# A change to a kernel

A Trainium2 kernel in raw Bass. Each change is traced through the code before it is run; then its result is given, and at the end why.

## The inputs

From the reference program:

~~~python
D_MODEL = 1024
BATCH = 1
SEQ = 512
DEPTH = 1
DEC_BATCH = 1
DEC_SEQ = 512
PAST_LEN = 128
GRID_W = 64
ROPE_THETA = 10000.0
Q_BLOCK = 128
RMS_EPS = 1e-6
GQA_HEADS = 8
GQA_KV_HEADS = 2
GQA_HEAD_DIM = 64
MLA_HEADS = 8
MLA_Q_LORA = 256
MLA_KV_LORA = 128
MLA_NOPE = 64
MLA_ROPE = 32
MLA_V = 64
D_GQA_OUT = GQA_HEADS * GQA_HEAD_DIM
D_MLA_OUT = MLA_HEADS * MLA_V
D_MIX = D_GQA_OUT + D_MLA_OUT
IN_SPLITS = (
    GQA_HEADS * GQA_HEAD_DIM,
    GQA_KV_HEADS * GQA_HEAD_DIM,
    GQA_KV_HEADS * GQA_HEAD_DIM,
    MLA_Q_LORA,
    MLA_KV_LORA,
    MLA_ROPE,
)
D_IN = sum(IN_SPLITS)
N_EXPERTS = 16
CAPACITY_FACTOR = 2
D_FF_EXPERT = 1024
kernel_name = "hybrid_gqa_mla_ec_moe_encoder"
_drawn_inputs = setup_inputs
def setup_inputs(seed: int = 0) -> dict:
    key = jax.random.key(seed)
    ks = jax.random.split(key, 24)
    f32 = jnp.float32
    def nrm(k, shape, fan_in):
        return jax.random.normal(k, shape, f32) * (fan_in ** -0.5)
    def gain(k, n):
        return 1.0 + 0.02 * jax.random.normal(k, (n,), f32)
    return {
        'x_prompt': jax.random.normal(ks[0], (BATCH, SEQ, D_MODEL), f32),
        'x_sample': jax.random.normal(ks[1], (DEC_BATCH, DEC_SEQ, D_MODEL), f32),
        'norm_attn': gain(ks[2], D_MODEL),
        'w_in': nrm(ks[3], (D_MODEL, D_IN), D_MODEL),
        'gqa_q_norm': gain(ks[4], GQA_HEAD_DIM),
        'gqa_k_norm': gain(ks[5], GQA_HEAD_DIM),
        'mla_q_a_norm': gain(ks[6], MLA_Q_LORA),
        'mla_w_uq': nrm(ks[7], (MLA_Q_LORA, MLA_HEADS * (MLA_NOPE + MLA_ROPE)), MLA_Q_LORA),
        'mla_q_nope_norm': gain(ks[8], MLA_NOPE),
        'mla_q_pe_norm': gain(ks[9], MLA_ROPE),
        'mla_kv_a_norm': gain(ks[10], MLA_KV_LORA),
        'mla_w_ukv': nrm(ks[11], (MLA_KV_LORA, MLA_HEADS * (MLA_NOPE + MLA_V)), MLA_KV_LORA),
        'mla_k_nope_norm': gain(ks[12], MLA_NOPE),
        'mla_k_pe_norm': gain(ks[13], MLA_ROPE),
        'out_norm_a': gain(ks[14], D_GQA_OUT),
        'out_norm_b': gain(ks[15], D_MLA_OUT),
        'w_o': nrm(ks[16], (D_MIX, D_MODEL), D_MIX),
        'norm_ffn': gain(ks[17], D_MODEL),
        'w_router': nrm(ks[18], (D_MODEL, N_EXPERTS), D_MODEL),
        'w_gate': nrm(ks[19], (N_EXPERTS, D_MODEL, D_FF_EXPERT), D_MODEL),
        'w_up': nrm(ks[20], (N_EXPERTS, D_MODEL, D_FF_EXPERT), D_MODEL),
        'w_down': nrm(ks[21], (N_EXPERTS, D_FF_EXPERT, D_MODEL), D_FF_EXPERT),
    }
def setup_inputs(seed=0):
    import zlib
    import numpy as np
    out = dict(_drawn_inputs(seed))
    spreads = {}
    factors = {'gqa_q_norm': 4.338,
     'gqa_k_norm': 3.893,
     'mla_q_a_norm': 3.763,
     'mla_q_nope_norm': 4.543,
     'mla_q_pe_norm': 6.606,
     'mla_k_nope_norm': 4.623,
     'mla_k_pe_norm': 7.026,
     'out_norm_a': 4.165,
     'out_norm_b': 4.308,
     'norm_ffn': 4.272}
    for name, (base, spread) in spreads.items():
        noise = np.random.default_rng([zlib.crc32(name.encode()), seed]).standard_normal(out[name].shape)
        drawn = base * np.exp(spread * noise) if base else spread * noise
        out[name] = __import__('jax').numpy.asarray(drawn.astype(out[name].dtype))
    for name, factor in factors.items():
        out[name] = (out[name] * factor).astype(out[name].dtype)
    return out
~~~

## The kernel

This version passes the check below. Parts that the changes do not touch are left out, as marked.

~~~python
from contextlib import ExitStack
import numpy as np
import concourse.bass as bass
from concourse import mybir
F32 = mybir.dt.float32
F32R = mybir.dt.float32r
U32 = mybir.dt.uint32
ALU = mybir.AluOpType
ACT = mybir.ActivationFunctionType
AX = mybir.AxisListType
P = 128
BANK = 512
EPS = 1e-6
SETS, SEQ, D = 2, 512, 1024
GRID_W, ROPE_THETA = 64, 10000.0
TS = SEQ // P
T = SETS * TS
KD = D // P
QH, KVH, HD = 8, 2, 64
MH, Q_LORA, KV_LORA, NOPE, PE_D, VD = 8, 256, 128, 64, 32, 64
QK = NOPE + PE_D
C_K = QH * HD
C_V = C_K + KVH * HD
C_CQ = C_V + KVH * HD
C_CKV = C_CQ + Q_LORA
C_KPE = C_CKV + KV_LORA
D_IN = C_KPE + PE_D
UQ = MH * QK
UKV = MH * (NOPE + VD)
KB = NOPE + PE_D + VD
HEADS = QH + MH
GROUP = QH // KVH
EXPERTS, FF = 16, 1024
CAP = 2 * SEQ // EXPERTS
CK = 4
CHUNK = CK * BANK
CHUNKS = 12
RING = 6
G_ATTN, G_QA, G_KVA, G_OUT, G_QN, G_KN, G_ROWS = 0, 8, 10, 11, 19, 20, 21
TAB = 2 * (HD + PE_D)
STATS = QH + KVH + 3
def rotary_tables():
    out = []
    for rot in (HD, PE_D):
        half = rot // 2
        inv = (ROPE_THETA ** (-np.arange(0, half, 2, dtype=np.float32) / half)).astype(np.float32)
        row = np.repeat(np.arange(SEQ // GRID_W, dtype=np.float32), GRID_W)
        col = np.tile(np.arange(GRID_W, dtype=np.float32), SEQ // GRID_W)
        r, c = row[:, None] * inv[None, :], col[:, None] * inv[None, :]
        angle = np.concatenate([r, r, c, c], axis=-1)
        sign = np.repeat(np.array([-1, 1, -1, 1], np.float32), rot // 4)
        out += [np.cos(angle), np.sin(angle) * sign]
    return np.concatenate(out, axis=1).astype(np.float32)
def inverse_counts():
    a = [1 / HD] * (QH + KVH) + [1 / Q_LORA, 1 / KV_LORA, 1 / PE_D] + [1 / NOPE] * MH + [1 / PE_D] * MH
    return np.tile(np.array(a, np.float32), (P, 1))
class Phase:
    def __init__(self, nc, suffix):
        self.nc, self.suffix, self.sems = nc, suffix, []
    def __enter__(self):
        return self
    def sem(self, name):
        self.sems.append(self.nc.alloc_semaphore(f"{name}_{self.suffix}"))
        return self.sems[-1]
    def __exit__(self, *failure):
        if failure[0] is None:
            self.nc.clear_and_free_semaphores(self.sems)
            self.nc.all_engine_barrier()
class Steps:
    def __init__(self, engine, sem):
        self.engine, self.sem, self.n = engine, sem, 0
    def did(self, instruction):
        instruction.then_inc(self.sem, 1)
        self.n += 1
    def wait(self):
        self.engine.wait_ge(self.sem, self.n)
def build(nc, a, out):
    x_dram = a["x"].rearrange("(t p) d -> t p d", p=P)
    out_rows = out.rearrange("(t p) d -> t p d", p=P)
    o_dram = nc.dram_tensor("attention_out", [T * P, D], F32).ap()
    o_rows = o_dram.rearrange("(t p) d -> t p d", p=P)
    h2_dram = nc.dram_tensor("h2", [T * P, D], F32).ap()
    h2_rows = h2_dram.rearrange("(t p) d -> t p d", p=P)
    with ExitStack() as ctx:
        sb = lambda name, shape, dt=F32: ctx.enter_context(nc.sbuf_tensor(name, shape, dt))
        ps = ctx.enter_context(nc.psum_tensor("ps", [P, 8, BANK], F32))
        def banks(first, n):
            return ps[:, first:first + n, :].rearrange("p b c -> p (b c)")
        k = {}
        k["ident"] = sb("ident", [P, P])
# ... lines 91 to 97 left out
        k["minus_half"] = sb("minus_half", [P, 16])
# ... lines 99 to 103 left out
        class Map:
            def __init__(self, at):
                self.at = at
            def __call__(self, name, shape, dt=F32):
                free = int(np.prod(shape[1:])) * 4
                t = nc.alloc_sbuf_tensor_at(name, shape, dt, offset=self.at)
                self.at += (free + 63) // 64 * 64
                return t
# ... lines 112 to 115 left out
        temps_at = rows.at
        stage = Map(arena)
        w_raw = stage("w_raw", [P, KD, D_IN])
        uq_raw = stage("uq_raw", [P, 2, UQ])
        ukv_raw = stage("ukv_raw", [P, UKV])
        assert stage.at <= temps_at
        tm = Map(temps_at)
        temps = {}
        temps["x"] = [tm(f"x{i}", [P, D]) for i in range(2)]
        temps["xhi"] = tm("xhi", [P, KD, P], F32R)
        temps["xlo"] = tm("xlo", [P, KD, P], F32R)
        temps["chi"] = tm("chi", [P, 3, P], F32R)
        temps["clo"] = tm("clo", [P, 3, P], F32R)
        temps["sq"] = tm("sq", [P, D_IN])
        temps["ra"] = tm("ra", [P, (QH + KVH) * HD])
        temps["gb"] = tm("gb", [P, TAB])
        temps["grow"] = tm("grow", [G_ROWS, P])
        temps["small"] = tm("small", [P, 128])
        weights_at = max(tm.at, temps_at + 33 * 1024 + 256)
        wm = Map(weights_at)
        w = {}
        w["whi"] = wm("whi", [P, KD, D_IN], F32R)
        w["wlo"] = wm("wlo", [P, KD, D_IN], F32R)
        w["uqhi"] = wm("uqhi", [P, 2, UQ], F32R)
        w["uqlo"] = wm("uqlo", [P, 2, UQ], F32R)
        w["ukvhi"] = wm("ukvhi", [P, UKV], F32R)
        w["ukvlo"] = wm("ukvlo", [P, UKV], F32R)
        end = nc.sbuf_usable_end // 64 * 64
        assert wm.at <= end, (wm.at, end)
        am = Map(temps_at)
        att = {}
        att["hi"] = [[am(f"{n}hi{i}", [P, SEQ], F32R) for i in range(2)] for n in "qk"]
        att["lo"] = [[am(f"{n}lo{i}", [P, SEQ], F32R) for i in range(2)] for n in "qk"]
        att["p"] = [am(f"prob{i}", [P, SEQ]) for i in range(2)]
        att["pthi"] = [am(f"probThi{i}", [P, TS, 2 * P], F32R) for i in range(2)]
        att["nmax"] = am("nmax", [P, HEADS * TS])
        att["sum"] = am("psum", [P, HEADS * TS])
        att["rsum"] = am("rsum", [P, HEADS * TS])
# ... lines 154 to 202 left out
        raw_loaded = [ctx.enter_context(nc.semaphore(f"raw_loaded{i}")) for i in range(RING)]
        o_stored = ctx.enter_context(nc.semaphore("o_stored"))
        wo_loaded = ctx.enter_context(nc.semaphore("wo_loaded"))
# ... lines 206 to 210 left out
def project(nc, s, a, x_dram, k, tp, w, pj, q_rows, kv_rows, w_raw, uq_raw, ukv_raw, ps, banks, o_stored):
    first = s == 0
    x, xhi, xlo, chi, clo, sq, ra, small = (tp[n] for n in ("x", "xhi", "xlo", "chi", "clo", "sq", "ra", "small"))
    ssx, rx = small[:, 0:TS], small[:, TS:2 * TS]
# ... lines 215 to 217 left out
    xt_ps = [banks(0, 1), banks(1, 1)]
# ... lines 219 to 221 left out
    with Phase(nc, s) as phase:
        sem = phase.sem
        x_loaded = [sem("x_loaded0"), sem("x_loaded1")]
# ... lines 225 to 228 left out
        ssx_done, rx_done = sem("ssx_done"), sem("rx_done")
        xt_ready, xhi_done, xlo_done = sem("xt_ready"), sem("xhi_done"), sem("xlo_done")
        proj_done, pj_done, c_normed = sem("proj_done"), sem("pj_done"), sem("c_normed")
# ... lines 232 to 234 left out
        stat_a, stat_k, stat_b = sem("stat_a"), sem("stat_k"), sem("stat_b")
        ra_done, rk_done, rb_done = sem("ra_done"), sem("rk_done"), sem("rb_done")
        vsteps, psteps = sem("vector_steps"), sem("pool_steps")
        with nc.Block() as block:
            @block.sync
            def _(sp):
                sp.dma_start(x[0][:], x_dram[TS * s]).then_inc(x_loaded[0], 16)
                if first:
                    sp.wait_ge(rows_set, 1)
# ... lines 244 to 253 left out
                for t in range(1, TS):
                    if t >= 2:
                        sp.wait_ge(xt_ready, 2 * (t - 1))
                        sp.wait_ge(ssx_done, t - 1)
                    sp.dma_start(x[t % 2][:], x_dram[TS * s + t]).then_inc(x_loaded[t % 2], 16)
            @block.gpsimd
            def _(pool):
                steps = Steps(pool, psteps)
                if first:
# ... lines 263 to 266 left out
                    for name, n in (("gqa_q_norm", HD), ("gqa_k_norm", HD), ("mla_q_pe_norm", PE_D), ("mla_k_pe_norm", PE_D)):
                        pool.dma_start(tp["gb"][:, at:at + n], a[name].partition_broadcast(P)).then_inc(tables_loaded, 16)
                        at += n
                    steps.did(pool.memset(k["minus_half"][:], -0.5))
                    steps.did(pool.memset(k["ident"][:], 0.0))
                    steps.wait()
                    pool.affine_select(out=k["ident"][:], in_=k["ident"][:], compare_op=ALU.not_equal, fill=1.0,
                                       base=0, pattern=[[-1, P]], channel_multiplier=1).then_inc(ident_ready, 1)
                    pool.wait_ge(const_loaded, 16)
                def inverse_root(dst, src, done):
                    steps.did(pool.tensor_scalar(src, src, 1.0, EPS, ALU.mult, ALU.add))
                    steps.wait()
                    pool.tensor_tensor(dst, src, k["minus_half"][:, 0:src.shape[1]], ALU.pow).then_inc(done, 1)
                def mean(src, at):
                    steps.did(pool.tensor_tensor(src, src, k["invn"][:, at:at + src.shape[1]], ALU.mult))
                    steps.wait()
                for t in range(TS + 2):
                    if t < TS:
                        pool.wait_ge(ssx_done, t + 1)
                        steps.did(pool.tensor_scalar(ssx[:, t:t + 1], ssx[:, t:t + 1], 1.0 / D, 0.0, ALU.mult, ALU.add))
                        steps.wait()
                        inverse_root(rx[:, t:t + 1], ssx[:, t:t + 1], rx_done)
                    if t >= 2:
                        pool.wait_ge(stat_k, t - 1)
                        mean(ssk, 0)
                        inverse_root(rsk, ssk, rk_done)
                        pool.wait_ge(stat_b, t - 1)
                        mean(ssb, STATS)
                        inverse_root(rsb, ssb, rb_done)
                    if t < TS:
                        pool.wait_ge(stat_a, t + 1)
                        mean(ssa, 0)
                        inverse_root(rsa, ssa, ra_done)
            @block.tensor
            def _(pe):
                if first:
                    pe.wait_ge(ident_ready, 1)
                    pe.wait_ge(gains_loaded, 7 * 16)
                    pe.transpose(ps[:, 5, 0:G_ROWS], tp["grow"][:], k["ident"][0:G_ROWS, 0:G_ROWS]).then_inc(gt_ready, 1)
                for t in range(TS + 2):
                    if t < TS:
                        pe.wait_ge(x_loaded[t % 2], 16 * (t // 2 + 1))
                        if t:
                            pe.wait_ge(xlo_done, 2 * t)
                        for b in range(2):
                            for i in range(4):
                                c = 4 * b + i
                                last = pe.transpose(xt_ps[b][:, i * P:(i + 1) * P], x[t % 2][:, c * P:(c + 1) * P], k["ident"][:])
                            last.then_inc(xt_ready, 1)
                    if t >= 2:
                        u = t - 2
                        pe.wait_ge(q_copied, u + 1)
                        if first and u == 0:
                            pe.wait_ge(wlo_done, KD + 3)
                        for n in range(2):
                            cols = slice(n * BANK, (n + 1) * BANK)
                            pe.matmul(u_ps[:, cols], chi[:, 2, :], w["ukvhi"][:, cols], start=True, stop=False)
                            pe.matmul(u_ps[:, cols], chi[:, 2, :], w["ukvlo"][:, cols], start=False, stop=False)
                            last = pe.matmul(u_ps[:, cols], clo[:, 2, :], w["ukvhi"][:, cols], start=False, stop=True)
                        last.then_inc(ukv_done, 1)
                    if t < TS:
                        if t:
                            pe.wait_ge(pj_done, 2 * t)
                        for c in range(KD):
                            pe.wait_ge(xlo_done, 2 * t + c // 4 + 1)
                            if first and t == 0:
                                pe.wait_ge(wlo_done, c + 1)
                            for lhs, rhs in ((xhi, "whi"), (xhi, "wlo"), (xlo, "whi")):
                                for lo, up in chunks:
                                    last = pe.matmul(pj_ps[:, lo:up], lhs[:, c, :], w[rhs][:, c, lo:up],
                                                     start=(c == 0 and rhs == "whi" and lhs is xhi),
                                                     stop=(c == KD - 1 and lhs is xlo))
                        last.then_inc(proj_done, 1)
                    if 1 <= t <= TS:
                        u = t - 1
                        pe.wait_ge(c_normed, u + 1)
                        if u == 0 and first:
                            pe.wait_ge(gcol_ready, 1)
                        if u:
                            pe.wait_ge(clo_done, u)
                        for i in range(3):
# ... lines 348 to 363 left out
            def _(act):
                def split_weights():
                    act.wait_ge(gcol_ready, 2)
                    for i in range(KD):
                        act.wait_ge(w_loaded[i], 16)
                        act.activation(w["whi"][:, i, :], w_raw[:, i, :], ACT.Copy,
                                       scale=k["gcol"][:, G_ATTN + i:G_ATTN + i + 1]).then_inc(whi_done, 1)
                    act.wait_ge(u_loaded, 32)
                    for i in range(2):
                        act.activation(w["uqhi"][:, i, :], uq_raw[:, i, :], ACT.Copy,
                                       scale=k["gcol"][:, G_QA + i:G_QA + i + 1]).then_inc(whi_done, 1)
                    act.activation(w["ukvhi"][:], ukv_raw[:], ACT.Copy, scale=k["gcol"][:, G_KVA:G_KVA + 1]).then_inc(whi_done, 1)
                for t in range(TS + 2):
                    if t < TS:
                        act.wait_ge(x_loaded[t % 2], 16 * (t // 2 + 1))
                        if t:
                            act.wait_ge(stat_a, t)
                            act.wait_ge(pj_done, 2 * t)
                        act.activation(sq[:, 0:D], x[t % 2][:], ACT.Square, accum_out=ssx[:, t:t + 1]).then_inc(ssx_done, 1)
                        for b in range(2):
                            act.wait_ge(xt_ready, 2 * t + b + 1)
                            if t and b == 0:
                                act.wait_ge(proj_done, t)
                            act.activation(xhi[:, 4 * b:4 * b + 4, :], xt_ps[b].rearrange("p (a c) -> p a c", a=4),
                                           ACT.Copy).then_inc(xhi_done, 1)
                        if first and t == 0:
                            split_weights()
                    if t >= 2:
                        u = t - 2
                        act.wait_ge(ukv_done, u + 1)
                        nope = u_ps.rearrange("p (h c) -> p h c", h=MH)[:, :, 0:NOPE]
                        act.activation(kv_rows[:, u, :, 0:NOPE], nope, ACT.Copy).then_inc(kn_done, 1)
                    if t < TS:
                        act.wait_ge(proj_done, t + 1)
                        act.wait_ge(rx_done, t + 1)
                        act.wait_ge(ssx_done, t + 1)
                        if t == 0:
                            if first:
                                act.wait_ge(wlo_done, KD + 3)
                            else:
                                act.wait_ge(o_stored, 16 * s)
                        act.activation(pj[:, t, :], pj_ps, ACT.Copy, scale=rx[:, t:t + 1]).then_inc(pj_done, 1)
                        act.activation(sq[:], pj_ps, ACT.Square, scale=rx[:, t:t + 1]).then_inc(pj_done, 1)
                    if 1 <= t <= TS:
                        u = t - 1
                        act.wait_ge(ct_ready, u + 1)
                        if u:
                            act.wait_ge(ukv_done, u)
                        act.activation(chi[:], c_ps.rearrange("p (a c) -> p a c", a=3), ACT.Copy).then_inc(chi_done, 1)
                        act.wait_ge(uq_done, u + 1)
                        act.activation(q_rows[:, u].rearrange("p (n h) c -> p n (h c)", n=2),
                                       ps[:, 6:8, 0:half], ACT.Copy).then_inc(q_copied, 1)
            @block.vector
            def _(dve):
                steps = Steps(dve, vsteps)
                def broadcast(col, n, m):
                    return col.unsqueeze(2).to_broadcast([P, n, m])
                def rotate(rows_ap, heads, rot, tab_ap, tmp):
                    v = rows_ap.rearrange("p h (a b q) -> p h a b q", a=2, b=2)
                    tv = tmp.rearrange("p (h a b q) -> p h a b q", h=heads, a=2, b=2)
                    sin = tab_ap[:, 1, :].rearrange("p (a b q) -> p a b q", a=2, b=2)
                    for b in range(2):
                        for i in range(2):
                            steps.did(dve.tensor_tensor(tv[:, :, i, b, :], v[:, :, i, 1 - b, :],
                                                        sin[:, i, b, :].unsqueeze(1).to_broadcast([P, heads, rot // 4]), ALU.mult))
                    steps.wait()
                    steps.did(dve.tensor_tensor(rows_ap, rows_ap, tab_ap[:, 0, :].unsqueeze(1).to_broadcast([P, heads, rot]), ALU.mult))
                    steps.wait()
                    return dve.tensor_tensor(rows_ap, rows_ap, tmp.rearrange("p (h c) -> p h c", h=heads), ALU.add)
                def split_weights():
                    for i in range(KD):
                        dve.wait_ge(whi_done, i + 1)
                        dve.scalar_tensor_tensor(out=w["wlo"][:, i, :], in0=w_raw[:, i, :], scalar=k["gcol"][:, G_ATTN + i:G_ATTN + i + 1],
                                                 in1=w["whi"][:, i, :].bitcast(F32), op0=ALU.mult, op1=ALU.subtract).then_inc(wlo_done, 1)
                    for i in range(2):
                        dve.wait_ge(whi_done, KD + 1 + i)
                        dve.scalar_tensor_tensor(out=w["uqlo"][:, i, :], in0=uq_raw[:, i, :], scalar=k["gcol"][:, G_QA + i:G_QA + i + 1],
                                                 in1=w["uqhi"][:, i, :].bitcast(F32), op0=ALU.mult, op1=ALU.subtract).then_inc(wlo_done, 1)
                    dve.wait_ge(whi_done, KD + 3)
                    dve.scalar_tensor_tensor(out=w["ukvlo"][:], in0=ukv_raw[:], scalar=k["gcol"][:, G_KVA:G_KVA + 1],
                                             in1=w["ukvhi"][:].bitcast(F32), op0=ALU.mult, op1=ALU.subtract).then_inc(wlo_done, 1)
                def tables():
                    dve.wait_ge(tables_loaded, 5 * 16)
                    at = 0
                    for name, rot, c0 in (("gq", HD, 0), ("gk", HD, 0), ("gqp", PE_D, 2 * HD), ("gkp", PE_D, 2 * HD)):
                        g = tp["gb"][:, at:at + rot]
                        gv = g.rearrange("p (a b q) -> p a b q", a=2, b=2)
                        at += rot
                        cos, sin = k["tab"][:, :, c0:c0 + rot], k["tab"][:, :, c0 + rot:c0 + 2 * rot]
                        steps.did(dve.tensor_tensor(k[name][:, :, 0, :], cos, g.unsqueeze(1).to_broadcast([P, TS, rot]), ALU.mult))
                        sv = sin.rearrange("p i (a b q) -> p i a b q", a=2, b=2)
                        ov = k[name][:, :, 1, :].rearrange("p i (a b q) -> p i a b q", a=2, b=2)
                        for i in range(2):
                            for b in range(2):
                                steps.did(dve.tensor_tensor(ov[:, :, i, b, :], sv[:, :, i, b, :],
                                                            gv[:, i, 1 - b, :].unsqueeze(1).to_broadcast([P, TS, rot // 4]), ALU.mult))
                    steps.wait()
                if first:
                    dve.wait_ge(gt_ready, 1)
                    dve.tensor_copy(k["gcol"][:], ps[:, 5, 0:G_ROWS]).then_inc(gcol_ready, 1)
                    dve.wait_ge(gcol_ready, 1)
                    dve.tensor_scalar(k["gcol"][:, G_QN:G_QN + 1], k["gcol"][:, G_QN:G_QN + 1], float(QK) ** -0.5, None,
                                      ALU.mult).then_inc(gcol_ready, 1)
                for t in range(TS + 2):
                    if t < TS:
                        for b in range(2):
                            dve.wait_ge(xhi_done, 2 * t + b + 1)
                            hi = xhi[:, 4 * b:4 * b + 4, :]
                            dve.tensor_tensor(xlo[:, 4 * b:4 * b + 4, :], xt_ps[b].rearrange("p (a c) -> p a c", a=4),
                                              hi.bitcast(F32), ALU.subtract).then_inc(xlo_done, 1)
                        if first and t == 0:
                            split_weights()
                            tables()
                    if t >= 2:
                        u = t - 2
                        dve.wait_ge(ukv_done, u + 1)
                        dve.wait_ge(kn_done, u + 1)
                        value = u_ps.rearrange("p (h c) -> p h c", h=MH)[:, :, NOPE:NOPE + VD]
                        dve.tensor_copy(kv_rows[:, u, :, QK:KB], value).then_inc(v_done, 1)
                        kn = kv_rows[:, u, :, 0:NOPE]
                        tmp = ra[:, 0:MH * NOPE].rearrange("p (h c) -> p h c", h=MH)
                        steps.wait()
                        steps.did(dve.tensor_tensor(tmp, kn, kn, ALU.mult))
                        steps.wait()
                        dve.tensor_reduce(ssk, tmp, AX.X, ALU.add).then_inc(stat_k, 1)
                        steps.did(dve.tensor_copy(kv_rows[:, u, :, NOPE:QK],
                                                  pj[:, u, C_KPE:D_IN].unsqueeze(1).to_broadcast([P, MH, PE_D])))
# ... lines 491 to 493 left out
                        steps.did(dve.tensor_tensor(tmp, q[:, :, 0:NOPE], q[:, :, 0:NOPE], ALU.mult))
                        steps.wait()
                        steps.did(dve.tensor_reduce(ssb[:, 0:MH], tmp, AX.X, ALU.add))
                        steps.wait()
                        tmp2 = ra[:, 0:MH * PE_D].rearrange("p (h c) -> p h c", h=MH)
                        steps.did(dve.tensor_tensor(tmp2, q[:, :, NOPE:QK], q[:, :, NOPE:QK], ALU.mult))
                        steps.wait()
                        dve.tensor_reduce(ssb[:, MH:2 * MH], tmp2, AX.X, ALU.add).then_inc(stat_b, 1)
                        dve.wait_ge(stat_b, u + 1)
                        dve.wait_ge(rk_done, u + 1)
# ... lines 504 to 506 left out
                        steps.did(dve.tensor_tensor(q[:, :, NOPE:QK], q[:, :, NOPE:QK], broadcast(rsb[:, MH:2 * MH], MH, PE_D), ALU.mult))
                        steps.wait()
                        steps.did(rotate(q[:, :, NOPE:QK], MH, PE_D, k["gqp"][:, u], ra[:, 0:MH * PE_D]))
                        steps.wait()
                    if 1 <= t <= TS:
                        u = t - 1
                        dve.wait_ge(chi_done, u + 1)
                        dve.tensor_tensor(clo[:], c_ps.rearrange("p (a c) -> p a c", a=3), chi[:].bitcast(F32),
                                          ALU.subtract).then_inc(clo_done, 1)
                    if t < TS:
                        row = pj[:, t, :]
                        dve.wait_ge(pj_done, 2 * t + 2)
                        heads = QH + KVH
                        steps.did(dve.tensor_reduce(ssa[:, heads:heads + 1], sq[:, C_CQ:C_CKV], AX.X, ALU.add))
                        steps.did(dve.tensor_reduce(ssa[:, heads + 1:heads + 2], sq[:, C_CKV:C_KPE], AX.X, ALU.add))
                        steps.did(dve.tensor_reduce(ssa[:, heads + 2:heads + 3], sq[:, C_KPE:D_IN], AX.X, ALU.add))
                        dve.tensor_reduce(ssa[:, 0:heads], sq[:, 0:C_V].rearrange("p (h c) -> p h c", h=heads),
                                          AX.X, ALU.add).then_inc(stat_a, 1)
                        dve.wait_ge(ra_done, t + 1)
                        steps.did(dve.tensor_scalar(row[:, C_CKV:C_KPE], row[:, C_CKV:C_KPE], rsa[:, heads + 1:heads + 2], None, ALU.mult))
                        dve.tensor_scalar(row[:, C_CQ:C_CKV], row[:, C_CQ:C_CKV], rsa[:, heads:heads + 1], None, ALU.mult).then_inc(c_normed, 1)
                        steps.did(dve.tensor_scalar(row[:, C_KPE:D_IN], row[:, C_KPE:D_IN], rsa[:, heads + 2:heads + 3], None, ALU.mult))
                        qk = row[:, 0:C_V].rearrange("p (h c) -> p h c", h=heads)
                        steps.did(dve.tensor_tensor(qk, qk, broadcast(rsa[:, 0:heads], heads, HD), ALU.mult))
                        steps.wait()
                        kpe = row[:, C_KPE:D_IN].rearrange("p (h c) -> p h c", h=1)
                        steps.did(rotate(kpe, 1, PE_D, k["gkp"][:, t], ra[:, 0:PE_D]))
                        steps.wait()
                        steps.did(rotate(qk[:, 0:QH], QH, HD, k["gq"][:, t], ra[:, 0:C_K]))
                        steps.did(rotate(qk[:, QH:], KVH, HD, k["gk"][:, t], ra[:, C_K:C_V]))
                        steps.wait()
def attend(nc, s, a, k, att, wo, pj, q_rows, kv_rows, ps, banks, o_rows, o_stored, wo_loaded):
    last_set = s == SETS - 1
    STEPS = 7
    units = [(h, i) for h in range(HEADS) for i in range(TS)]
    NU = len(units)
# ... lines 543 to 554 left out
    S_BANKS, T_BANKS, OT_BANK, O_BANK, PREP = (0, 1, 2), (3, 4), 5, 6, 7
    PAIRS = NU // 2
    pthi, ptlo, ot, otv = (att[n] for n in ("pthi", "ptlo", "ot", "otv"))
    with Phase(nc, s) as phase:
# ... lines 559 to 565 left out
        with nc.Block() as block:
            def value_of(h):
                if h < QH:
                    c = C_V + h // GROUP * HD
                    return pj[:, :, c:c + HD]
                return kv_rows[:, :, h - QH, QK:KB]
            def pair_cols(u):
                return slice(u % 2 * P, (u % 2 + 1) * P)
            @block.sync
            def _(sp):
                if last_set:
                    for i in range(KD // 2):
                        sp.dma_start(wo["raw"][:, 2 * i:2 * i + 2, :],
                                     a["w_o"].rearrange("(k p) n -> p k n", p=P)[:, 2 * i:2 * i + 2, :]).then_inc(wo_loaded, 16)
                sp.wait_ge(o_done, HEADS)
                sp.dma_start(o_rows[TS * s:TS * (s + 1)].rearrange("t p d -> p t d"), pj[:, :, 0:D]).then_inc(o_stored, 16)
# ... lines 582 to 611 left out
                def transpose_probs(u):
                    pe.wait_ge(exp_done, u + 1)
                    if u >= 2:
                        pe.wait_ge(ptlo_done, u - 1)
                    for i in range(TS):
                        cols = slice(i * P, (i + 1) * P)
                        last = pe.transpose(ps[:, T_BANKS[u % 2], cols], att["p"][u % 2][:, cols], k["ident"][:])
                    last.then_inc(pt_ready, 1)
# ... lines 620 to 635 left out
                def transpose_output(h):
                    pe.wait_ge(ot_added, h + 1)
                    if h:
                        pe.wait_ge(o_done, h)
                    for i in range(TS):
                        last = pe.transpose(ps[:, O_BANK, i * VD:(i + 1) * VD], ot[:, i * P:(i + 1) * P], k["ident"][0:VD, 0:VD])
                    last.then_inc(o_ready, 1)
# ... lines 643 to 656 left out
            def _(act):
                def prepare(kind, h):
# ... lines 659 to 669 left out
                    if h < QH and kind == "q":
                        act.activation(dst[0:HD, :], src[0:HD, :], ACT.Copy, scale=float(HD) ** -0.5).then_inc(prep_hi, 1)
                    elif h < QH:
                        act.activation(dst[0:HD, :], src[0:HD, :], ACT.Copy)
                        act.activation(dst[HD:P, :], src[0:HD, :], ACT.Copy).then_inc(prep_hi, 1)
                    else:
                        g = G_QN if kind == "q" else G_KN
                        act.activation(dst[0:QK, :], src[0:QK, :], ACT.Copy, scale=k["gcol"][0:QK, g:g + 1]).then_inc(prep_hi, 1)
                def split_values(h):
                    if key_of[h] >= 2:
                        act.wait_ge(pv_done, TS // 2 * (h - 1))
                    act.activation(att["v"][key_of[h] % 2][:, :, 0, :], value_of(h), ACT.Copy).then_inc(vhi_done, 1)
# ... lines 682 to 773 left out
def load_chunk(sp, a, moe, raw_loaded, e, j):
    slot = moe["raw"][j % RING]
    if j < 8:
        half, group, name = j // 4, j % 4 // 2, "w_gate" if j % 2 == 0 else "w_up"
        src = a[name][bass.ds(e, 1), group * CK * P:(group + 1) * CK * P, half * BANK:(half + 1) * BANK]
        src = src.rearrange("e (k p) n -> p (e k) n", p=P)
        dst = slot[:].rearrange("p (k n) -> p k n", k=CK)
    else:
        i = 2 * (j - 8)
        src = a["w_down"][bass.ds(e, 1), i * P:(i + 2) * P, :].rearrange("e (k p) n -> p (e k) n", p=P)
        dst = slot[:].rearrange("p (k n) -> p k n", k=2)
    sp.dma_start(dst, src).then_inc(raw_loaded[j % RING], 16)
def route(nc, a, x_dram, k, wo, moe, ps, banks, o_rows, out_rows, h2_rows, raw_loaded, o_stored):
    o, xr, h2, gffn, sq, wr, small = (wo[n] for n in ("o", "x", "h2", "gffn", "sq", "wr", "small"))
# ... lines 788 to 792 left out
    OT, WO, HT, LG, AT = (0, 1), banks(2, 2), (4, 5), ps[:, 6, 0:EXPERTS], ps[0:EXPERTS, 7, 0:P]
# ... lines 794 to 805 left out
            def _(sp):
                sp.wait_ge(o_stored, 16 * SETS)
                sp.dma_start(gffn[:], a["norm_ffn"].partition_broadcast(P)).then_inc(small_loaded, 16)
                sp.dma_start(wr[:], a["w_router"].rearrange("(k p) e -> p k e", p=P)).then_inc(small_loaded, 16)
                for t in range(T):
                    if t >= 2:
                        sp.wait_ge(ot_ready, 2 * (t - 1))
                        sp.wait_ge(x1_done, 2 * (t - 1))
                    sp.dma_start(o[t % 2][:], o_rows[t]).then_inc(o_loaded[t % 2], 16)
                    sp.dma_start(xr[t % 2][:], x_dram[t]).then_inc(xr_loaded[t % 2], 16)
                    if t < RING:
                        load_chunk(sp, a, moe, raw_loaded, 0, t)
# ... lines 818 to 820 left out
                def inverse_root(dst, src, n, done):
                    steps.did(pool.tensor_scalar(src, src, 1.0 / n, EPS, ALU.mult, ALU.add))
                    steps.wait()
                    pool.tensor_tensor(dst, src, k["minus_half"][:, 0:src.shape[1]], ALU.pow).then_inc(done, 1)
# ... lines 825 to 968 left out
def top_tokens(dve, k, s, steps):
    aff = k["affT"][:, s * SEQ:(s + 1) * SEQ]
    for r in range(CAP // 8):
        cols = slice(s * CAP + 8 * r, s * CAP + 8 * r + 8)
        steps.did(dve.max(k["gates"][:, cols], aff))
        steps.wait()
        steps.did(dve.max_index(k["idx8"][:, cols], k["gates"][:, cols], aff))
        steps.wait()
        steps.did(dve.match_replace(aff, k["gates"][:, cols], aff, -1.0))
        steps.wait()
def experts(nc, a, k, moe, ps, banks, out, h2_dram, raw_loaded):
    raw, hi, lo = moe["raw"], moe["hi"], moe["lo"]
    xe, xehi, xelo, silu, h, hthi, htlo, y = (moe[n] for n in ("xe", "xehi", "xelo", "silu", "h", "hthi", "htlo", "y"))
    X, G, U, Y = (0, 1), (2, 3), (4, 5), (6, 7)
    LAST = EXPERTS - 1
# ... lines 984 to 987 left out
        xe_loaded, xt_ready, xehi_done, xelo_done = sem("xe_loaded"), sem("xe_transposed"), sem("xehi_done"), sem("xelo_done")
# ... lines 989 to 996 left out
                def load(e, j, c):
                    sp.reg_mov(need_split, c - RING + 1)
                    sp.wait_ge(raw_loaded[0], 16)
                    sp.wait_ge(lo_done, need_split)
                    load_chunk(sp, a, moe, raw_loaded, e, j)
# ... lines 1002 to 1011 left out
                def gather(e, turn):
                    pool.tensor_copy(moe["take"][:], moe["idxT"][:, bass.ds(e, 1)]).then_inc(psteps, 1)
                    pool.reg_mov(need_copied, turn + 1)
                    pool.wait_ge(idx_ready, 1)
                    pool.wait_ge(psteps, need_copied)
                    pool.indirect_dma_start(xe[:, :], None, h2_dram, bass.IndirectOffsetOnAxis(moe["take"][:, 0:1], 0)).then_inc(xe_loaded, 16)
                def add_rows(e):
                    pool.tensor_copy(moe["give"][:], moe["idxT"][:, bass.ds(e, 1)]).then_inc(y_free, 1)
                    pool.wait_ge(idx_ready, 1)
                    pool.wait_ge(y_free, e + 1)
                    pool.wait_ge(y_done, 2 * e + 2)
                    pool.indirect_dma_start(out, bass.IndirectOffsetOnAxis(moe["give"][:, 0:1], 0), y[:, :], None,
                                            compute_op=ALU.add).then_inc(added, 16)
                    pool.wait_ge(added, 16 * e + 16)
# ... lines 1026 to 1035 left out
                def transposes(src, bank, cols, ready):
                    for i in range(4):
                        last = pe.transpose(ps[:, bank, i * P:(i + 1) * P], src[:, cols + i * P:cols + (i + 1) * P], k["ident"][:])
                    last.then_inc(ready, 1)
# ... lines 1040 to 1057 left out
                def down(e, j):
                    pe.wait_ge(lo_done, e * CHUNKS + j + 1)
                    w = j % RING
                    for i in range(2):
                        f = 2 * (j - 8) + i
                        for lhs, part in ((hthi, hi), (hthi, lo), (htlo, hi)):
                            for n in range(2):
                                cols = slice(i * D + n * BANK, i * D + (n + 1) * BANK)
                                last = pe.matmul(ps[:, Y[n], :], lhs[:, f, :], part[w][:, cols],
                                                 start=(f == 0 and part is hi and lhs is hthi), stop=(f == KD - 1 and lhs is htlo))
                    last.then_inc(y_ready if j == CHUNKS - 1 else chunk_used, 1)
# ... lines 1069 to 1113 left out
                def split(e, j, wait=True):
                    act.wait_ge(raw_loaded[j % RING], 16 * (e * (CHUNKS // RING) + j // RING + 1))
                    if wait:
                        wait_used(act, e, j)
                    act.activation(hi[j % RING][:], raw[j % RING][:], ACT.Copy).then_inc(hi_done, 1)
                def high(dst, b, ready, n, done):
                    act.wait_ge(ready, n)
                    act.activation(dst[:, 4 * b:4 * b + 4, :], ps[:, X[b], :].rearrange("p (a c) -> p a c", a=4), ACT.Copy).then_inc(done, 1)
                def gate(e, half):
                    act.wait_ge(gu_done, 2 * e + half + 1)
                    act.activation(silu[:, half * BANK:(half + 1) * BANK], ps[:, G[half], :], ACT.Silu).then_inc(silu_done, 1)
# ... lines 1125 to 1161 left out
                def split(e, j):
                    dve.wait_ge(hi_done, e * CHUNKS + j + 1)
                    dve.tensor_tensor(lo[j % RING][:], raw[j % RING][:], hi[j % RING][:].bitcast(F32), ALU.subtract).then_inc(lo_done, 1)
                def low(dst, part, b, ready, n, done):
                    dve.wait_ge(ready, n)
                    cols = slice(4 * b, 4 * b + 4)
                    dve.tensor_tensor(dst[:, cols, :], ps[:, X[b], :].rearrange("p (a c) -> p a c", a=4),
                                      part[:, cols, :].bitcast(F32), ALU.subtract).then_inc(done, 1)
                def product(e, half):
                    cols = slice(half * BANK, (half + 1) * BANK)
                    dve.wait_ge(silu_done, 2 * e + half + 1)
                    dve.tensor_tensor(h[:, cols], ps[:, U[half], :], silu[:, cols], ALU.mult).then_inc(h_done, 1)
# ... lines 1174 to 1208 left out
_WEIGHTS = ["norm_attn", "w_in", "gqa_q_norm", "gqa_k_norm", "mla_q_a_norm", "mla_w_uq", "mla_q_nope_norm",
            "mla_q_pe_norm", "mla_kv_a_norm", "mla_w_ukv", "mla_k_nope_norm", "mla_k_pe_norm", "out_norm_a",
            "out_norm_b", "w_o", "norm_ffn", "w_router", "w_gate", "w_up", "w_down"]
def kernel(x_prompt, x_sample, **weights):
# ... lines 1213 to 1221 left out
    aps = {n: nc.dram_tensor(f"in_{n}", v.shape, _mybir.dt.from_np(v.dtype), kind="ExternalInput").ap() for n, v in named.items()}
    out = nc.dram_tensor("out", (SETS * SEQ, D), _mybir.dt.float32, kind="ExternalOutput").ap()
# ... lines 1224 to 1228 left out
~~~

## The check

Each version is built for the chip and then run in the instruction-level simulator with its race detector on. The run must end, and the outputs must be finite and agree with the reference within bounds. A version can fail by a data race, a semaphore race, a deadlock, NaN or inf, wrong values, a read of memory that it has not written, or a refusal by the build. The simulator fills memory that was never written with NaN and refuses most reads of bytes that still belong to an earlier tile.

## Change 1, to the kernel above

~~~diff
--- before.py
+++ after.py
@@ -122,8 +122,6 @@
         tm = Map(temps_at)
         temps = {}
         temps["x"] = [tm(f"x{i}", [P, D]) for i in range(2)]
-        temps["xhi"] = tm("xhi", [P, KD, P], F32R)
-        temps["xlo"] = tm("xlo", [P, KD, P], F32R)
         temps["chi"] = tm("chi", [P, 3, P], F32R)
         temps["clo"] = tm("clo", [P, 3, P], F32R)
         temps["sq"] = tm("sq", [P, D_IN])
@@ -131,7 +129,7 @@
         temps["gb"] = tm("gb", [P, TAB])
         temps["grow"] = tm("grow", [G_ROWS, P])
         temps["small"] = tm("small", [P, 128])
-        weights_at = max(tm.at, temps_at + 33 * 1024 + 256)
+        weights_at = temps_at + 33 * 1024 + 256
         wm = Map(weights_at)
         w = {}
         w["whi"] = wm("whi", [P, KD, D_IN], F32R)
@@ -141,7 +139,10 @@
         w["ukvhi"] = wm("ukvhi", [P, UKV], F32R)
         w["ukvlo"] = wm("ukvlo", [P, UKV], F32R)
         end = nc.sbuf_usable_end // 64 * 64
-        assert wm.at <= end, (wm.at, end)
+        w_end = wm.at
+        temps["xhi"] = [tm("xhi0", [P, KD, P], F32R), wm("xhi1", [P, KD, P], F32R)]
+        temps["xlo"] = [tm("xlo0", [P, KD, P], F32R), wm("xlo1", [P, KD, P], F32R)]
+        assert wm.at <= end and tm.at <= weights_at
         am = Map(temps_at)
         att = {}
         att["hi"] = [[am(f"{n}hi{i}", [P, SEQ], F32R) for i in range(2)] for n in "qk"]
@@ -280,12 +281,15 @@
                 def mean(src, at):
                     steps.did(pool.tensor_tensor(src, src, k["invn"][:, at:at + src.shape[1]], ALU.mult))
                     steps.wait()
+                def x_norm(t):
+                    pool.wait_ge(ssx_done, t + 1)
+                    steps.did(pool.tensor_scalar(ssx[:, t:t + 1], ssx[:, t:t + 1], 1.0 / D, EPS, ALU.mult, ALU.add))
+                    steps.wait()
+                    pool.tensor_tensor(rx[:, t:t + 1], ssx[:, t:t + 1], k["minus_half"][:, 0:1], ALU.pow).then_inc(rx_done, 1)
+                x_norm(0)
                 for t in range(TS + 2):
-                    if t < TS:
-                        pool.wait_ge(ssx_done, t + 1)
-                        steps.did(pool.tensor_scalar(ssx[:, t:t + 1], ssx[:, t:t + 1], 1.0 / D, 0.0, ALU.mult, ALU.add))
-                        steps.wait()
-                        inverse_root(rx[:, t:t + 1], ssx[:, t:t + 1], rx_done)
+                    if t + 1 < TS:
+                        x_norm(t + 1)
                     if t >= 2:
                         pool.wait_ge(stat_k, t - 1)
                         mean(ssk, 0)
@@ -303,16 +307,19 @@
                     pe.wait_ge(ident_ready, 1)
                     pe.wait_ge(gains_loaded, 7 * 16)
                     pe.transpose(ps[:, 5, 0:G_ROWS], tp["grow"][:], k["ident"][0:G_ROWS, 0:G_ROWS]).then_inc(gt_ready, 1)
+                def x_transposes(t):
+                    pe.wait_ge(x_loaded[t % 2], 16 * (t // 2 + 1))
+                    if t:
+                        pe.wait_ge(xlo_done, 2 * t)
+                    for b in range(2):
+                        for i in range(4):
+                            c = 4 * b + i
+                            last = pe.transpose(xt_ps[b][:, i * P:(i + 1) * P], x[t % 2][:, c * P:(c + 1) * P], k["ident"][:])
+                        last.then_inc(xt_ready, 1)
+                x_transposes(0)
                 for t in range(TS + 2):
-                    if t < TS:
-                        pe.wait_ge(x_loaded[t % 2], 16 * (t // 2 + 1))
-                        if t:
-                            pe.wait_ge(xlo_done, 2 * t)
-                        for b in range(2):
-                            for i in range(4):
-                                c = 4 * b + i
-                                last = pe.transpose(xt_ps[b][:, i * P:(i + 1) * P], x[t % 2][:, c * P:(c + 1) * P], k["ident"][:])
-                            last.then_inc(xt_ready, 1)
+                    if t + 1 < TS:
+                        x_transposes(t + 1)
                     if t >= 2:
                         u = t - 2
                         pe.wait_ge(q_copied, u + 1)
@@ -331,11 +338,11 @@
                             pe.wait_ge(xlo_done, 2 * t + c // 4 + 1)
                             if first and t == 0:
                                 pe.wait_ge(wlo_done, c + 1)
-                            for lhs, rhs in ((xhi, "whi"), (xhi, "wlo"), (xlo, "whi")):
+                            for lhs, rhs in ((xhi[t % 2], "whi"), (xhi[t % 2], "wlo"), (xlo[t % 2], "whi")):
                                 for lo, up in chunks:
                                     last = pe.matmul(pj_ps[:, lo:up], lhs[:, c, :], w[rhs][:, c, lo:up],
-                                                     start=(c == 0 and rhs == "whi" and lhs is xhi),
-                                                     stop=(c == KD - 1 and lhs is xlo))
+                                                     start=(c == 0 and rhs == "whi" and lhs is xhi[t % 2]),
+                                                     stop=(c == KD - 1 and lhs is xlo[t % 2]))
                         last.then_inc(proj_done, 1)
                     if 1 <= t <= TS:
                         u = t - 1
@@ -373,21 +380,26 @@
                         act.activation(w["uqhi"][:, i, :], uq_raw[:, i, :], ACT.Copy,
                                        scale=k["gcol"][:, G_QA + i:G_QA + i + 1]).then_inc(whi_done, 1)
                     act.activation(w["ukvhi"][:], ukv_raw[:], ACT.Copy, scale=k["gcol"][:, G_KVA:G_KVA + 1]).then_inc(whi_done, 1)
+                def x_high(t):
+                    act.wait_ge(x_loaded[t % 2], 16 * (t // 2 + 1))
+                    if t:
+                        act.wait_ge(ssx_done, t)
+                    if t >= 2:
+                        act.wait_ge(stat_a, t - 1)
+                        act.wait_ge(pj_done, 2 * (t - 1))
+                    act.activation(sq[:, 0:D], x[t % 2][:], ACT.Square, accum_out=ssx[:, t:t + 1]).then_inc(ssx_done, 1)
+                    for b in range(2):
+                        act.wait_ge(xt_ready, 2 * t + b + 1)
+                        if t >= 2 and b == 0:
+                            act.wait_ge(proj_done, t - 1)
+                        act.activation(xhi[t % 2][:, 4 * b:4 * b + 4, :], xt_ps[b].rearrange("p (a c) -> p a c", a=4),
+                                       ACT.Copy).then_inc(xhi_done, 1)
+                x_high(0)
+                if first:
+                    split_weights()
                 for t in range(TS + 2):
-                    if t < TS:
-                        act.wait_ge(x_loaded[t % 2], 16 * (t // 2 + 1))
-                        if t:
-                            act.wait_ge(stat_a, t)
-                            act.wait_ge(pj_done, 2 * t)
-                        act.activation(sq[:, 0:D], x[t % 2][:], ACT.Square, accum_out=ssx[:, t:t + 1]).then_inc(ssx_done, 1)
-                        for b in range(2):
-                            act.wait_ge(xt_ready, 2 * t + b + 1)
-                            if t and b == 0:
-                                act.wait_ge(proj_done, t)
-                            act.activation(xhi[:, 4 * b:4 * b + 4, :], xt_ps[b].rearrange("p (a c) -> p a c", a=4),
-                                           ACT.Copy).then_inc(xhi_done, 1)
-                        if first and t == 0:
-                            split_weights()
+                    if t + 1 < TS:
+                        x_high(t + 1)
                     if t >= 2:
                         u = t - 2
                         act.wait_ge(ukv_done, u + 1)
@@ -396,7 +408,7 @@
                     if t < TS:
                         act.wait_ge(proj_done, t + 1)
                         act.wait_ge(rx_done, t + 1)
-                        act.wait_ge(ssx_done, t + 1)
+                        act.wait_ge(ssx_done, min(t + 2, TS))
                         if t == 0:
                             if first:
                                 act.wait_ge(wlo_done, KD + 3)
@@ -464,16 +476,19 @@
                     dve.wait_ge(gcol_ready, 1)
                     dve.tensor_scalar(k["gcol"][:, G_QN:G_QN + 1], k["gcol"][:, G_QN:G_QN + 1], float(QK) ** -0.5, None,
                                       ALU.mult).then_inc(gcol_ready, 1)
+                def x_low(t):
+                    for b in range(2):
+                        dve.wait_ge(xhi_done, 2 * t + b + 1)
+                        cols = slice(4 * b, 4 * b + 4)
+                        dve.tensor_tensor(xlo[t % 2][:, cols, :], xt_ps[b].rearrange("p (a c) -> p a c", a=4),
+                                          xhi[t % 2][:, cols, :].bitcast(F32), ALU.subtract).then_inc(xlo_done, 1)
+                x_low(0)
+                if first:
+                    split_weights()
+                    tables()
                 for t in range(TS + 2):
-                    if t < TS:
-                        for b in range(2):
-                            dve.wait_ge(xhi_done, 2 * t + b + 1)
-                            hi = xhi[:, 4 * b:4 * b + 4, :]
-                            dve.tensor_tensor(xlo[:, 4 * b:4 * b + 4, :], xt_ps[b].rearrange("p (a c) -> p a c", a=4),
-                                              hi.bitcast(F32), ALU.subtract).then_inc(xlo_done, 1)
-                        if first and t == 0:
-                            split_weights()
-                            tables()
+                    if t + 1 < TS:
+                        x_low(t + 1)
                     if t >= 2:
                         u = t - 2
                         dve.wait_ge(ukv_done, u + 1)
~~~

### Trace

1. Hunks in order.
 - `temps["xhi"]`, `temps["xlo"]` leave the `tm` map.
 - `weights_at` becomes a fixed `temps_at + 33 * 1024 + 256`.
 - `xhi0`/`xlo0` go at the tail of `tm`, `xhi1`/`xlo1` at the tail of `wm`. The new name `w_end` appears, and the assert now covers both maps.
 - Pool: `x_norm` runs one tile ahead (`ssx`, `rx`, `rx_done`).
 - PE: `x_transposes` runs one tile ahead (banks 0 and 1, `xt_ready`), and the projection picks `xhi[t % 2]`, `xlo[t % 2]`.
 - ACT: `x_high` runs one tile ahead (`sq`, `ssx`, `xhi`), with altered waits on `stat_a`, `pj_done`, `proj_done`. The pj block waits `min(t + 2, TS)` on `ssx_done`.
 - DVE: `x_low` runs one tile ahead, with `split_weights` and `tables` after `x_low(0)`.

2. Space. Without xhi/xlo, `tm` holds 8192 (x) + 3072 (chi, clo) + 4736 (sq) + 2560 (ra) + 768 + 512 + 512 = 20352 bytes. With xhi0 and xlo0 at 4096 each it reaches 28544, under 34048. The old max also chose 34048, so the weights do not move. The weights take 75776 + 12288 + 8192 = 96256, and xhi1/xlo1 add 8192. The absolute end depends on the left-out part of `build`, so that total cannot be formed. The new buffers are written by `x_high` and `x_low` before `proj` reads them.

3. Do the start and stop flags survive the list? `lhs is xhi[t % 2]` compares the same list element that the tuple holds. Start is true only for c=0 with the first xhi/whi pass, and stop only for c=7 with xlo. The identity test is sound.

4. Are banks 0 and 1 reused safely? `x_transposes(t)` has `pe.wait_ge(xlo_done, 2 * t)`. For t=1 that is 2, both halves of `x_low(0)`. Each `x_low` half waits for the matching `xhi_done`, so ACT's read has ended too. For t=3 the value is 6. Closed by that wait.

5. Are the two xhi/xlo slots reused safely? `x_high(2)` writes `xhi[0]`, which `proj(0)` reads. It waits `proj_done` 1, raised by the last matmul, and PE matmuls complete in program order. `x_low(2)` writes `xlo[0]` after `xhi_done` 5, which follows that wait. `x_high(3)` waits `proj_done` 2 for slot 1. Tile 1 has a fresh slot.

6. Does anything deadlock?
 - Iteration 0: `x_transposes(1)` needs `xlo_done` 2 from the DVE prologue. ACT runs `split_weights` before `x_high(1)`, and its `gcol_ready` 2 comes from DVE's opening lines. DVE's `x_low(1)` then needs `xhi_done` 4, which ACT gives without proj(0). Pool's `x_norm(1)` needs `ssx_done` 2 from the same `x_high(1)`.
 - Iteration 1: `x_high(2)` needs x[0] reloaded (`xt_ready` 2, `ssx_done` 1), `stat_a` 1 and `pj_done` 2, all from iteration 0. Pool's `x_norm(2)` comes after it has served `ra_done` 1.
 - Iteration 2: `x_high(3)` needs `stat_a` 2. DVE gives that after `clo(0)`, which rests on `chi_done` 1 from ACT's iteration 1.
 - Iteration 3 has no lookahead. No cycle appears.

7. Pool arithmetic. `x_norm` does ssx/D + EPS and then the power, as the two former multiply-add steps did together. `steps.wait()` separates the two instructions. The columns of different tiles are disjoint, and `ssx_done` t+1 precedes the read.

8. Now `sq`. Removed with the old ACT block: for every t ≥ 1, `act.wait_ge(stat_a, t)` and `act.wait_ge(pj_done, 2 * t)`, ahead of any write to sq for tile t. DVE's four `tensor_reduce` calls of tile t read sq and end in `stat_a` t+1. ACT's second pj activation of tile t+1 writes all of sq again. Which wait keeps that write behind the read?
 - Tile 1: ACT iteration 1 begins with `x_high(2)`, which waits `stat_a` 1. `act.activation(sq[:], pj_ps, ACT.Square, ...)` for tile 1 comes later in ACT's order. Covered.
 - Tile 2: iteration 2 begins with `x_high(3)`, which waits `stat_a` 2. Covered.
 - Tile 3: in iteration 3, `if t + 1 < TS` is 4 < 4, false. No `x_high(4)` exists, so no wait on `stat_a` 3 is issued. The waits before the Square are `ukv_done` 2, `proj_done` 4, `rx_done` 4 and `ssx_done` min(5,4)=4.

9. Does any of those four imply `stat_a` 3 indirectly?
 - `ssx_done` 4 is ACT's own `x_high(3)`, which waited only `stat_a` 2.
 - `rx_done` 4 comes from `x_norm(3)` at the head of Pool iteration 2. Pool waits `stat_a` 3 at the end of that iteration, so the signal precedes it.
 - `proj_done` 4 needs PE's `pj_done` 6 and `xlo_done` 8. `pj_done` 6 is ACT's write of tile 2, which is what DVE is about to read, not the end of the read. `xlo_done` 8 is `x_low(3)`, at the head of DVE iteration 2, before the tile 2 reductions.
 - `ukv_done` 2 needs `q_copied` 2, hence PE's work for u=1, which waits `c_normed` 2 and `clo_done` 1. `c_normed` 2 belongs to DVE iteration 1. Even `clo(1)` stands before the reductions in DVE iteration 2. Part of that PE block is left out (the lines after `for i in range(3):`). It works on u=1, and in DVE iteration 2 the printed DVE signals that other engines wait for after the tile 2 reductions are `stat_a` 3 and `c_normed` 3. PE's printed wait for `c_normed` 3 comes in its iteration 3, after proj(3).

 So ACT's Square of tile 3 writes sq while nothing orders DVE's reductions of tile 2 before it. DVE reaches those reductions only after `x_low(3)`, the long u=0 block with its waits on Pool, and `clo(1)`. The write-write pair on sq between tiles 2 and 3 is ordered, through `pj_done` 6 and `proj_done` 4. The read of sq is the one left open.

10. Remaining sq writers. `x_high(1)` follows `x_high(0)` under `ssx_done` 1. The pj Square of tile t follows `x_high(t+1)` under `ssx_done` t+2. `x_high(t+1)` follows the pj Square of tile t-1 under `pj_done` 2t and `stat_a` t. These are covered. x[t%2] reloads wait for the transposes and the Square of tile t-2, which is enough.

11. Weighing. Layout, flags, slots and progress hold. The one fault is the lost `stat_a` 3 before the tile 3 Square into `sq`, present in both sets. Actual timing may let DVE finish first, because proj(3) is long, so the values could come out right. The accesses remain unordered, and the race detector should be the first to object. Forecast: a data race on sq, ACT write against DVE read. The left-out PE lines leave a little doubt.

Verdict before the run: it fails with a data race (chance of passing: 10 in 100).

### Result

The version failed with a data race.

~~~text
RaceCondition: Single-core race (core 0)
WRITE(sq_59) without proper synchronization with prior op READ(sq_59) which is DVE instruction #113, but this WRITE is only synchronized with DVE instructions through #112.
Prior Instruction I-1044 : DVE TensorReduce wait:S[pj_done_0]>=6 out=[dt.float32@small_63_set+18:[[128, 128], [1, 1]]] in=[dt.float32@sq_59_set+768:[[1184, 128], [1, 256]]] op=AluOpType.add axis=AxisListType.X  update:S[vector_steps_0]++1
Current Instruction I-851 : ACT Activation out=[dt.float32@sq_59_set:[[1184, 128], [1, 1184]]] in=[dt.float32@ps_set+1024:[[4096, 128], [1, 1184]], 0, dt.float32@small_63_set+7:[[128, 128], [1, 1]], 0] func=ActivationFunctionType.Square  update:S[pj_done_0]++1
~~~

## Trying a fix

Steps 8 and 9 found this: DVE #113, waiting `pj_done_0` >= 6, reads `sq_59` for tile 2, and ACT I-851 overwrites it for tile 3. The Square itself must wait `stat_a` t; `x_high` has no call left to carry it for tile 3.

~~~diff
--- before.py
+++ after.py
@@ -416,4 +416,6 @@
                                 act.wait_ge(o_stored, 16 * s)
                         act.activation(pj[:, t, :], pj_ps, ACT.Copy, scale=rx[:, t:t + 1]).then_inc(pj_done, 1)
+                        if t:
+                            act.wait_ge(stat_a, t)
                         act.activation(sq[:], pj_ps, ACT.Square, scale=rx[:, t:t + 1]).then_inc(pj_done, 1)
                     if 1 <= t <= TS:
~~~

`stat_a` 3 follows all four tile 2 reductions, so the tile 3 Square comes after them; tiles 1 and 2 gain no new condition. The risk is a deadlock: DVE reaches `stat_a` 3 with `xhi_done` 8, `kn_done` 1, `chi_done` 2 and `pj_done` 6, all raised by ACT before iteration 3, so none appears. No space or count changes. A fault in left-out lines is the remaining doubt. Chance of passing: 91 in 100.

The patched version passed the check.

The pass confirms that the added `stat_a` wait orders the tile 3 Square behind the tile 2 reductions, and that no deadlock follows; the patched version was not run on a chip. It cures the fault and keeps the whole lookahead. At tiles 1 and 2 the wait repeats one that `x_high` already made, and the scaled copy into `pj` stays ahead of it.

## Why change 1 failed

A buffer that one engine reads may be overwritten by another only once the write is ordered after that read. `stat_a` t is that signal for `sq`, because DVE raises it with the last reduction of tile t-1. Before the change, ACT's tile block waited for it at every t from 1 to 3, ahead of both writes to `sq`.

The Trainium skill's architecture overview says that engines run in parallel and synchronize only through semaphores, and that unsynced access to one memory is a real hazard. A chip could therefore sum overwritten squares; whether its timing does so was not tested.

The trace in hindsight. The forecast was right. Step 8 decided it: "No `x_high(4)` exists, so no wait on `stat_a` 3 is issued", and step 9 showed that none of the four remaining printed waits implies it. A slip, without effect on the verdict, stands in step 6: it credits `xt_ready` 2 and `ssx_done` 1 to iteration 0, though `x_transposes(0)` and `x_high(0)` raise them before the loop. Step 9 left a doubt over left-out PE lines, and the message settles it: the write is synchronized only through DVE #112, just before the reduction. Step 2's open space total and step 6's progress question are settled for the simulator, since the patched version, with the same layout and lookahead, passed. "Present in both sets" in step 11 follows from the shared code; for set 1 the failing version's run does not show it.

To carry over. When a loop is pipelined by moving a stage one iteration ahead, list every wait that the moved block carried for later instructions of the same engine, and check the last iteration, where the guarded lookahead call and its waits vanish.
